# A change to a kernel

A Trainium2 kernel in Tile for eight cores. Each change is traced through the code before it is run; then its result is given, and at the end why.

## The inputs

From the reference program:

~~~python
D_MODEL = 1024
BATCH = 1
SEQ = 2048
DEPTH = 1
HEAD_DIM = 64
MIX_WIDTH = D_MODEL
FOURIER_WIDTH = MIX_WIDTH // 2
ATTN_WIDTH = MIX_WIDTH - FOURIER_WIDTH
N_FOURIER_GROUPS = FOURIER_WIDTH // HEAD_DIM
N_SLOTS = ATTN_WIDTH // HEAD_DIM
DILATED_CONFIGS = ((128, 1), (512, 4), (2048, 16))
N_CFG = len(DILATED_CONFIGS)
N_ATTN_HEADS = N_SLOTS * N_CFG
QKV_WIDTH = N_ATTN_HEADS * HEAD_DIM
IN_WIDTH = 2 * FOURIER_WIDTH + 3 * QKV_WIDTH + ATTN_WIDTH
SPLIT_POINTS = tuple(int(p) for p in np.cumsum([FOURIER_WIDTH, FOURIER_WIDTH, QKV_WIDTH, QKV_WIDTH, QKV_WIDTH]))
NORM_EPS = 1e-6
MASK_VALUE = -1e30
kernel_name = "hymba_fnet_longnet_encoder_block"
_drawn_inputs = setup_float32
def setup_float32(seed: int = 0) -> dict:
    key = jax.random.key(0)
    ks = jax.random.split(key, 7)
    x = jax.random.normal(ks[0], (BATCH, SEQ, D_MODEL), jnp.float32)
    norm_w = 1.0 + 0.02 * jax.random.normal(ks[1], (D_MODEL,), jnp.float32)
    w_in = jax.random.normal(ks[2], (D_MODEL, IN_WIDTH), jnp.float32) * D_MODEL ** -0.5
    q_norm_w = 1.0 + 0.02 * jax.random.normal(ks[3], (N_ATTN_HEADS, HEAD_DIM), jnp.float32)
    k_norm_w = 1.0 + 0.02 * jax.random.normal(ks[4], (N_ATTN_HEADS, HEAD_DIM), jnp.float32)
    w_fourier = jax.random.normal(ks[5], (N_FOURIER_GROUPS, HEAD_DIM, HEAD_DIM), jnp.float32) * HEAD_DIM ** -0.5
    w_out = jax.random.normal(ks[6], (MIX_WIDTH, D_MODEL), jnp.float32) * MIX_WIDTH ** -0.5
    return {"x": x, "norm_w": norm_w, "w_in": w_in, "q_norm_w": q_norm_w,
            "k_norm_w": k_norm_w, "w_fourier": w_fourier, "w_out": w_out}
def setup_float32(seed=0):
    import zlib
    import numpy as np
    out = dict(_drawn_inputs(seed))
    spreads = {}
    factors = {'norm_w': 5.991, 'q_norm_w': 8.0, 'k_norm_w': 8.0}
    for name, (base, spread) in spreads.items():
        noise = np.random.default_rng([zlib.crc32(name.encode()), seed]).standard_normal(out[name].shape)
        drawn = base * np.exp(spread * noise) if base else spread * noise
        out[name] = __import__('jax').numpy.asarray(drawn.astype(out[name].dtype))
    for name, factor in factors.items():
        out[name] = (out[name] * factor).astype(out[name].dtype)
    return out
def setup_inputs():
    return {k: jnp.asarray(v).astype(jnp.bfloat16) for k, v in setup_float32(0).items()}
~~~

## The kernel

This version passes the check below.

~~~python
import math
import ml_dtypes
import numpy as np
import concourse.bass as bass
from concourse import mybir
from concourse.libnrt import PhysicalAddress
from concourse.replica_groups import get_dma_mask_from_physical, logical_to_physical_core_id
BF = mybir.dt.bfloat16
FH = mybir.dt.float16
F32 = mybir.dt.float32
ACT = mybir.ActivationFunctionType
OP = mybir.AluOpType
GROUPS = [list(range(8))]
NEG = -1e30
def input_shard_spec():
    return {}
def _tables():
    p = np.arange(128)
    t = {}
    q = np.arange(128)[:, None]
    k = np.arange(256)[None, :] - 64
    rel = np.abs(k - q)
    bias = np.zeros((8, 128, 1664), np.float32)
    for s in range(8):
        for c, dil in enumerate((1, 4)):
            for v in range(3):
                b = np.where(rel <= 64, -(2.0 ** -(s + 1)) * dil * rel, NEG)
                if v == 1:
                    b[:, :64] = NEG
                if v == 2:
                    b[:, 192:] = NEG
                bias[s, :, c * 768 + v * 256:c * 768 + (v + 1) * 256] = b
        r3 = np.abs(q - np.arange(128)[None])
        bias[s, :, 1536:1664] = np.where(r3 <= 64, -(2.0 ** -(s + 1)) * 16 * r3, NEG)
    t["bias"] = bias
    cols = []
    at = {}
    def add(name, a):
        at[name] = (sum(c.shape[1] for c in cols), a.shape[1])
        cols.append(a.astype(np.float32))
    eye = np.eye(128)
    add("eye", eye)
    add("pair", ((p % 64)[:, None] == (p % 64)[None]) / 1024.0)
    add("ones", np.kron(np.eye(2), np.ones((64, 64))) / 64.0)
    add("f1m", (p // 16)[:, None] == np.arange(8)[None])
    add("f1r", (p % 16)[:, None] == np.arange(16)[None])
    add("f2m", (p // 4)[:, None] == np.arange(32)[None])
    add("f2r", (p % 4)[:, None] == np.arange(4)[None])
    add("b1m", (p % 8)[:, None] == np.arange(8)[None])
    add("b1r", (p // 8)[:, None] == np.arange(16)[None])
    add("b2m", (p % 32)[:, None] == np.arange(32)[None])
    add("b2r", (p // 32)[:, None] == np.arange(4)[None])
    kl, r = p // 16, p % 16
    k2, klc = p // 8, p % 8
    same = kl[:, None] == klc[None]
    ang = 2 * np.pi * r[:, None] * k2[None] / 16
    add("bc", np.cos(ang) * same)
    add("bs", np.sin(ang) * same)
    c64 = np.arange(64)
    a64 = 2 * np.pi * np.outer(c64, c64) / 64
    dd = np.zeros((128, 128))
    dd[:64, :64] = np.cos(a64)
    dd[:64, 64:] = -np.sin(a64)
    add("dd", dd)
    t["const"] = np.concatenate(cols, 1)
    t["at"] = at
    i = np.arange(128)
    ft = np.zeros((128, 16, 2, 128))
    for r_ in range(16):
        a = 2 * np.pi * ((16 * i + r_)[:, None] * i[None]) / 2048
        ft[:, r_, 0] = np.cos(a)
        ft[:, r_, 1] = np.sin(a)
    t["ft"] = ft
    return t
def kernel(tc, ins, outs):
    nc = tc.nc
    x = ins["x"][0]
    out = outs[0][0]
    w_in, w_out = ins["w_in"], ins["w_out"]
    T = _tables()
    bf = ml_dtypes.bfloat16
    d_bias = nc.inline_tensor(T["bias"].astype(bf), name="c_bias")
    d_const = nc.inline_tensor(T["const"].astype(bf), name="c_const")
    d_ft = nc.inline_tensor(T["ft"].astype(bf), name="c_ft")
    at = T["at"]
    ncst = T["const"].shape[1]
    d_turn = nc.dram_tensor("d_turn", [128, 16, 128], BF)
    d_v = nc.dram_tensor("d_v", [2560, 256], BF)
    with tc.sbuf_pool(name="sb", bufs=1) as sb, tc.sbuf_pool(name="wk", bufs=2) as wk, \
            tc.psum_pool(name="ps", bufs=3) as ps, tc.psum_pool(name="ps1", bufs=1) as ps1, \
            tc.psum_pool(name="ps2", bufs=2) as ps2:
        nc.scalar.add_instruction(mybir.InstLoadActFuncSet(
            name=nc.get_next_instruction_name(), engine=mybir.EngineType.Activation, act_func_set_id=6))
        pid = nc.sync.partition_id()
        def mm(*a, **k):
            tc.keep_in_program_order(nc.tensor.matmul(*a, **k))
        def tp(*a):
            tc.keep_in_program_order(nc.tensor.transpose(*a))
        xo = sb.tile([128, 4, 512], BF, name="xo")
        xv = x.rearrange("(j c i) (h f) -> c j h i f", j=4, c=8, h=2)
        def load_x(j):
            nc.sync.dma_start(out=xo[:, j, :], in_=xv[bass.ds(pid, 1), j].rearrange("a h i f -> (a h) i f"))
        cst = sb.tile([128, ncst], BF, name="cst")
        nc.scalar.dma_start(out=cst[:], in_=d_const[:, :])
        nwr = sb.tile([8, 128], BF, name="nwr")
        nc.scalar.dma_start(out=nwr[:], in_=ins["norm_w"].rearrange("(k p) -> k p", p=128))
        def C(name):
            a, n = at[name]
            return cst[:, a:a + n]
        eye = C("eye")
        def load_w(tile, slot, g):
            nc.sync.dma_start(
                out=tile[:, :, slot * 64:(slot + 1) * 64],
                in_=w_in.rearrange("(k p) f -> p k f", p=128)[:, :, bass.ds(pid * 64 + g * 512, 64)],
            )
        wt = {n: sb.tile([128, 8, 128], BF, name="w" + n) for n in "ABCG"}
        wv = sb.tile([128, 8, 256], BF, name="wv")
        bias = sb.tile([128, 1664], BF, name="bias")
        load_x(0)
        for i, g in enumerate((2, 3, 5, 6, 4, 7)):
            load_w(wt["ABC"[i // 2]], i % 2, g)
            if i in (1, 2, 3):
                load_x(i)
        hwr = sb.tile([1, 6, 64], BF, name="hwr")
        for i, n in enumerate(("q_norm_w", "k_norm_w")):
            nc.sync.dma_start(out=hwr[0:1, 3 * i:3 * i + 3, :], in_=ins[n].rearrange("(c s) d -> s c d", c=3)[bass.ds(pid, 1)])
        def load_rest(after):
            for t in (wv[0:1, 0, 0:256:64], bias[0:1, 0:1], wt["G"][0:1, 0, 0:128:64], ft[0:1, 0, 0, 0:1], wfg[0:1, 0:1], zero[0:1, 0, 0:1]):
                nc.vector.tensor_copy(out=t, in_=after.to_broadcast([1, t.shape[1]]))
            for a in (0, 2304):
                nc.sync.dma_start(out=d_v[a:a + 256, :].rearrange("(a p) c -> p a c", p=128), in_=zero[:])
            nc.sync.dma_start(out=bias[:], in_=d_bias[bass.ds(pid, 1), :, :].rearrange("a p f -> (a p) f"))
            for i, g in enumerate((8, 9, 10, 0)):
                load_w(wv, i, g)
            load_w(wt["G"], 0, 1)
            load_w(wt["G"], 1, 11)
            nc.sync.dma_start(out=ft[:], in_=d_ft[:, :, :, :])
            nc.sync.dma_start(out=wfg[:], in_=ins["w_fourier"][bass.ds(pid, 1), :, :].rearrange("a p f -> (a p) f"))
        wfg = sb.tile([64, 64], BF, name="wfg")
        zero = sb.tile([128, 2, 256], BF, name="zero")
        nc.gpsimd.memset(zero[:], 0.0)
        ft = sb.tile([128, 16, 2, 128], BF, name="ft", tag="t8")
        eps = sb.tile([128, 1], F32, name="eps")
        nc.vector.memset(eps[:], 1e-6)
        one = sb.tile([1, 1], BF, name="one")
        nc.vector.memset(one[:], 1.0)
        pw = ps1.tile([128, 8], F32, name="pw", tag="misc")
        mm(pw[:], lhsT=nwr[:], rhs=eye[0:8, 0:8], start=True, stop=True)
        nw = sb.tile([128, 8], F32, name="nw")
        nc.vector.tensor_copy(out=nw[:], in_=pw[:])
        hn = sb.tile([128, 4, 8, 512], FH, name="hn", tag="t32")
        pair = sb.tile([128, 128], F32, name="pair")
        nc.vector.tensor_copy(out=pair[:], in_=C("pair"))
        eyeh = sb.tile([128, 128], FH, name="eyeh")
        nc.vector.tensor_copy(out=eyeh[:], in_=eye)
        ss = sb.tile([128, 4], F32, name="ss")
        rs = sb.tile([128, 4], F32, name="rs")
        lnx = sb.tile([128, 4], F32, name="lnx")
        mine = sb.tile([128, 4, 8, 64], FH, name="mine", tag="t4a")
        with tc.collective(replica_groups=GROUPS, shared_outs=[hn[:]], sems=4) as cc:
            for j in range(4):
                sq = wk.tile([128, 512], F32, name="xsq", tag="wa")
                nc.vector.tensor_tensor_reduce(
                    out=sq[:], in0=xo[:, j, :], in1=xo[:, j, :], scale=1.0, scalar=0.0, op0=OP.mult, op1=OP.add,
                    accum_out=ss[:, j:j + 1])
                pm = ps1.tile([128, 1], F32, name="pm", tag="misc")
                mm(pm[:], lhsT=pair[:], rhs=ss[:, j:j + 1], start=True, stop=True)
                nc.scalar.activation(out=lnx[:, j:j + 1], in_=pm[:], func=ACT.Ln, bias=eps[:, 0:1])
                nc.scalar.activation(out=rs[:, j:j + 1], in_=lnx[:, j:j + 1], func=ACT.Exp, scale=-0.5)
                xs = wk.tile([128, 512], FH, name="xs")
                nc.vector.tensor_scalar(out=xs[:], in0=xo[:, j, :], scalar1=rs[:, j:j + 1], scalar2=None, op0=OP.mult)
                pt = ps.tile([128, 4, 128], FH, name="pt", tag="mm")
                for k in range(4):
                    tp(pt[:, k, :], xs[:, k * 128:(k + 1) * 128], eyeh[:])
                nc.vector.tensor_tensor(
                    out=mine[:, j].rearrange("p (h k) t -> p k h t", h=2), in0=pt[:].rearrange("p k (h t) -> p k h t", h=2),
                    in1=nw[:].rearrange("p (h k) -> p k h", h=2).unsqueeze(3).to_broadcast([128, 4, 2, 64]), op=OP.mult)
                inc = cc.remote_dma_broadcast_einops(
                    hn[:, j], mine[:, j].rearrange("p k t -> p (k t)"), remote_sem=cc.sems[j], repeat="R p f -> S p R f")
                cc.wait_inc(cc.sems[j], inc, acquire=[hn[:, j]])
        load_rest(mine[0:1, 3, 0, 0:1])
        hw = sb.tile([128, 3], F32, name="hw")
        def head_weights():
            ph = ps1.tile([128, 3], F32, name="ph", tag="misc")
            for a in range(3):
                for h in range(2):
                    i = (0, 1, 3, 4, 2, 5)[2 * a + h]
                    mm(ph[h * 64:(h + 1) * 64, a:a + 1], lhsT=hwr[0:1, i, :], rhs=one[:], start=True, stop=True)
            nc.vector.tensor_copy(out=hw[:], in_=ph[:])
            nc.vector.tensor_scalar(out=hw[:, 0:1], in0=ph[:, 0:1], scalar1=0.125, scalar2=None, op0=OP.mult)
            nc.vector.tensor_scalar(out=hw[0:64, 2:3], in0=ph[0:64, 2:3], scalar1=0.125, scalar2=None, op0=OP.mult)
        def hview(j):
            return hn[:, j].rearrange("p c (k t) -> p c k t", k=8)
        nat = sb.tile([128, 8, 2048], FH, name="nat", tag="big")
        natv = nat[:].rearrange("p k (j c t) -> p j k c t", j=4, c=8)
        for j in range(4):
            nc.vector.tensor_copy(out=natv[:, j], in_=hview(j).rearrange("p c k t -> p k c t"))
        qk = sb.tile([128, 2048 + 2 * 2560 + 4096], FH, name="qk", tag="qk")
        q12 = qk[:, 0:2048]
        k1 = qk[:, 2048:4608]
        k2 = qk[:, 4608:7168]
        q3 = qk[:, 7168:9216]
        k3 = qk[:, 9216:11264]
        nc.gpsimd.memset(k1[64:128, :], 0.0)
        nc.gpsimd.memset(k2[0:64, :], 0.0)
        nc.gpsimd.memset(k3[64:128, :], 0.0)
        for k, lo in ((k1, 0), (k2, 64)):
            nc.gpsimd.memset(k[lo:lo + 64, 0:256], 0.0)
            nc.gpsimd.memset(k[lo:lo + 64, 2304:2560], 0.0)
        P1 = sb.tile([128, 16, 256], BF, name="P1")
        P2 = sb.tile([128, 16, 256], BF, name="P2")
        P3 = sb.tile([128, 16, 128], BF, name="P3")
        nm = sb.tile([128, 48], F32, name="nm")
        mb = sb.tile([128, 48], BF, name="mb")
        def soft(P, col, nk, bias_at, pS, idx):
            S = wk.tile([128, 256], F32, name="S", tag="S", bufs=4)
            nc.vector.tensor_tensor_reduce(
                out=S[:, 0:nk], in0=pS[:, 0:nk], in1=bias[:, bias_at:bias_at + nk], scale=-1.0, scalar=3e38,
                op0=OP.add, op1=OP.min, accum_out=nm[:, col:col + 1])
            nc.scalar.activation(out=P[:, idx, :], in_=S[:, 0:nk], func=ACT.Exp, scale=-1.0, bias=nm[:, col:col + 1])
        def att1(b):
            pS = ps2.tile([128, 256], F32, name="pS", tag="S")
            mm(pS[:], lhsT=q12[:, b * 128:(b + 1) * 128], rhs=k1[:, 192 + b * 128:448 + b * 128], start=True, stop=True)
            soft(P1, b, 256, {0: 256, 15: 512}.get(b, 0), pS, b)
        def att2(j, r4):
            pS = ps2.tile([128, 256], F32, name="pS", tag="S")
            q0 = j * 512 + r4
            mm(pS[:], lhsT=q12[:, q0:q0 + 509:4], rhs=k2[:, q0:q0 + 1021:4], start=True, stop=True)
            soft(P2, 16 + j * 4 + r4, 256, 768 + {0: 256, 3: 512}.get(j, 0), pS, j * 4 + r4)
        def att3(r):
            pS = ps2.tile([128, 256], F32, name="pS", tag="S")
            mm(pS[:, 0:128], lhsT=q3[:, r::16], rhs=k3[:, r::16], start=True, stop=True)
            soft(P3, 32 + r, 128, 1536, pS, r)
        def proj(wn, j, mid=None):
            pp = ps.tile([128, 512], F32, name="pp", tag="mm")
            for k in range(8):
                if k == 6 and mid:
                    mid()
                mm(pp[:], lhsT=wt[wn][:, k, :], rhs=hview(j)[:, :, k, :], start=(k == 0), stop=(k == 7))
            return pp
        ones_b = C("ones")
        def finish(j, a, pp, sq):
            pn = ps1.tile([128, 512], F32, name="pn", tag="misc")
            mm(pn[:], lhsT=ones_b, rhs=sq[:], start=True, stop=True)
            ln = wk.tile([128, 512], F32, name="ln", tag="wb")
            nc.scalar.activation(out=ln[:], in_=pn[:], func=ACT.Ln, bias=eps[:, 0:1])
            rr = wk.tile([128, 512], F32, name="rr", tag="wc")
            nc.scalar.activation(out=rr[:], in_=ln[:], func=ACT.Exp, scale=-0.5)
            t0 = j * 512
            parts = [
                [(q12[:, t0:t0 + 512], 0, 128)],
                [(k1[0:64, 256 + t0:768 + t0], 0, 64), (k2[64:128, 256 + t0:768 + t0], 64, 128)],
                [(q3[:, t0:t0 + 512], 0, 128), (k3[0:64, t0:t0 + 512], 64, 128)],
            ][a]
            for dst, lo, hi in parts:
                nc.vector.scalar_tensor_tensor(
                    out=dst, in0=pp[lo:hi, :], scalar=hw[lo:hi, a:a + 1], in1=rr[lo:hi, :], op0=OP.mult, op1=OP.mult)
        todo = []
        def score():
            if todo:
                f, *args = todo.pop(0)
                f(*args)
        def last(p):
            if p:
                finish(*p)
            if p is None:
                head_weights()
            score()
        prev = None
        for j in range(4):
            for a, wn in enumerate("ABC"):
                pp = proj(wn, j, lambda: last(prev))
                sq = wk.tile([128, 512], BF, name="sq")
                nc.scalar.activation(out=sq[:], in_=pp[:], func=ACT.Square)
                prev = (j, a, pp, sq)
            todo += [(att1, b) for b in range(4 * j - 1, 4 * j + 3) if b >= 0]
            if j:
                todo += [(att2, j - 1, r4) for r4 in range(4)]
        todo += [(att1, 15)] + [(att2, 3, r4) for r4 in range(4)] + [(att3, r) for r in range(16)]
        finish(*prev)
        wo = sb.tile([128, 8, 1024], BF, name="wo", tag="qk")
        V1 = sb.tile([128, 17, 128], BF, name="V1")
        V2 = sb.tile([128, 20, 128], BF, name="V2")
        V3 = sb.tile([128, 16, 128], BF, name="V3")
        U = sb.tile([128, 16, 64], BF, name="U")
        for v in (V1, V2, V3):
            nc.gpsimd.memset(v[:, :, 0:64], 1.0)
        VS = sb.tile([128, 16, 256], BF, name="VS")
        for g in range(8):
            pv = ps.tile([128, 2, 256], F32, name="pv", tag="mm")
            for b in range(2):
                t0 = (g * 2 + b) * 128
                score()
                for k in range(8):
                    if k in (3, 6):
                        score()
                    mm(pv[:, b, :], lhsT=nat[:, k, t0:t0 + 128], rhs=wv[:, k, :], start=(k == 0), stop=(k == 7))
            (nc.vector.tensor_copy)(out=VS[:, g * 2:g * 2 + 2, :], in_=pv[:])
            if g % 2:
                t0 = 256 + (g - 1) * 256
                nc.sync.dma_start(out=d_v[t0:t0 + 512, :].rearrange("(b p) c -> p b c", p=128), in_=VS[:, g * 2 - 2:g * 2 + 2, :])
        d_mid = d_v[256:2304, :].rearrange("(p r) c -> p r c", r=16)
        nc.sync.dma_start(out=U[:], in_=d_mid[:, :, 192:256])
        nc.sync.dma_start(out=V1[:, :, 64:128], in_=d_v[192:2368, 0:64].rearrange("(b p) c -> p b c", p=128))
        for j in range(5):
            nc.sync.dma_start(out=V2[:, j * 4:j * 4 + 4, 64:128], in_=d_v[j * 512:j * 512 + 512, 64:128].rearrange("(p r) c -> p r c", r=4))
        nc.sync.dma_start(out=V3[:, :, 64:128], in_=d_mid[:, :, 128:192])
        while todo:
            score()
        wov = w_out.rearrange("(s g d) f -> s d g f", s=2, d=64)
        for s in range(2):
            tc.keep_in_program_order(nc.sync.dma_start(out=wo[s * 64:(s + 1) * 64, :, :], in_=wov[s]))
        sg = sb.tile([128, 4, 512], BF, name="sg")
        def gate(j):
            pp = proj("G", j)
            e1 = wk.tile([128, 512], F32, name="e1", tag="wa")
            nc.scalar.activation(out=e1[:], in_=pp[:], func=ACT.Exp, scale=-1.0)
            e2 = wk.tile([128, 512], F32, name="e2", tag="wb")
            nc.scalar.activation(out=e2[:], in_=e1[:], func=ACT.Ln, bias=1.0)
            e3 = wk.tile([128, 512], F32, name="e3", tag="wc")
            nc.scalar.activation(out=e3[:], in_=e2[:], func=ACT.Exp, scale=-1.0)
            nc.vector.tensor_tensor(out=sg[:, j, :], in0=pp[:], in1=e3[:], op=OP.mult)
        gate(0)
        nc.vector.tensor_scalar(out=mb[:], in0=nm[:], scalar1=-1.0, scalar2=None, op0=OP.mult)
        l1 = sb.tile([128, 16, 8], BF, name="l1")
        nc.vector.tensor_tensor(
            out=l1[:], in0=mb[:, 0:16].unsqueeze(2).to_broadcast([128, 16, 8]),
            in1=C("f1m").unsqueeze(1).to_broadcast([128, 16, 8]), op=OP.mult)
        l2 = sb.tile([128, 4, 4, 32], BF, name="l2")
        for r4 in range(4):
            nc.vector.tensor_tensor(
                out=l2[:, r4], in0=mb[:, 16 + r4:32:4].unsqueeze(2).to_broadcast([128, 4, 32]),
                in1=C("f2m").unsqueeze(1).to_broadcast([128, 4, 32]), op=OP.mult)
        pl = ps1.tile([128, 2, 16], F32, name="pl", tag="misc")
        mm(pl[:, 0, :], lhsT=l1[:].rearrange("p b i -> p (b i)"), rhs=C("f1r"), start=True, stop=False, skip_group_check=True)
        for r4 in range(4):
            mm(pl[:, 1, r4::4], lhsT=l2[:, r4].rearrange("p j i -> p (j i)"), rhs=C("f2r"), start=False, stop=(r4 == 3), skip_group_check=True)
        mt = sb.tile([128, 16], F32, name="mt")
        nc.vector.tensor_tensor(out=mt[:], in0=pl[:, 0, :], in1=mb[:, 32:48], op=OP.max)
        M = sb.tile([128, 16], BF, name="M")
        nc.vector.tensor_tensor(out=M[:], in0=pl[:, 1, :], in1=mt[:], op=OP.max)
        b1 = sb.tile([128, 8, 16], BF, name="b1")
        nc.vector.tensor_tensor(
            out=b1[:], in0=M[:].unsqueeze(1).to_broadcast([128, 8, 16]),
            in1=C("b1m").unsqueeze(2).to_broadcast([128, 8, 16]), op=OP.mult)
        b2 = sb.tile([128, 4, 32, 4], BF, name="b2")
        for r4 in range(4):
            nc.vector.tensor_tensor(
                out=b2[:, r4], in0=M[:, r4::4].unsqueeze(1).to_broadcast([128, 32, 4]),
                in1=C("b2m").unsqueeze(2).to_broadcast([128, 32, 4]), op=OP.mult)
        gate(1)
        pb = ps1.tile([128, 2, 16], F32, name="pb", tag="misc")
        mm(pb[:, 0, :], lhsT=b1[:].rearrange("p i r -> p (i r)"), rhs=C("b1r"), start=True, stop=False, skip_group_check=True)
        for r4 in range(4):
            mm(pb[:, 1, r4::4], lhsT=b2[:, r4].rearrange("p i q -> p (i q)"), rhs=C("b2r"), start=False, stop=(r4 == 3), skip_group_check=True)
        dm = sb.tile([128, 48], F32, name="dm")
        nc.vector.scalar_tensor_tensor(
            out=dm[:, 0:32], in0=nm[:, 0:32], scalar=-1.0, in1=pb[:].rearrange("p a b -> p (a b)"), op0=OP.mult, op1=OP.subtract)
        nc.vector.scalar_tensor_tensor(
            out=dm[:, 32:48], in0=nm[:, 32:48], scalar=-1.0, in1=M[:], op0=OP.mult, op1=OP.subtract)
        wc = sb.tile([128, 48], F32, name="wc")
        nc.scalar.activation(out=wc[:], in_=dm[:], func=ACT.Exp)
        gate(2)
        gate(3)
        def scale(P, i, col, eng):
            w = wc[:, col:col + 1]
            if eng == "A":
                nc.scalar.activation(out=P[:, i, :], in_=P[:, i, :], func=ACT.Copy, scale=w)
            else:
                e = nc.vector if eng == "D" else nc.gpsimd
                e.tensor_scalar(out=P[:, i, :], in0=P[:, i, :], scalar1=w, scalar2=None, op0=OP.mult)
        for i in range(16):
            scale(P3, i, 32 + i, "D")
        for i in range(16):
            scale(P1, i, i, "D")
            scale(P2, i, 16 + i, "AAGA"[i % 4])
        PT = sb.tile([128, 80, 128], BF, name="PT", tag="big")
        P1T = PT[:, 0:32].rearrange("p (b h) q -> p b h q", h=2)
        P2T = PT[:, 32:64].rearrange("p (b h) q -> p b h q", h=2)
        P3T = PT[:, 64:80]
        n = 0
        def evac(dst, src):
            nonlocal n
            n += 1
            if n % 2:
                nc.vector.tensor_copy(out=dst, in_=src)
            else:
                nc.scalar.copy(out=dst, in_=src)
        def trans3(g):
            pt = ps2.tile([128, 8, 128], BF, name="pT", tag="S")
            for b in range(8):
                tp(pt[:, b, :], P3[:, g * 8 + b, :], eye)
            evac(P3T[:, g * 8:(g + 1) * 8, :], pt[:])
        def trans(g):
            for P, PTx in ((P1, P1T), (P2, P2T)):
                pt = ps2.tile([128, 4, 2, 128], BF, name="pT", tag="S")
                for b in range(4):
                    for h in range(2):
                        tp(pt[:, b, h, :], P[:, g * 4 + b, h * 128:(h + 1) * 128], eye)
                evac(PTx[:, g * 4:(g + 1) * 4], pt[:])
        G = sb.tile([128, 16, 128], BF, name="G", tag="t4b")
        def fourier1(g):
            pg = ps.tile([128, 4, 2, 64], F32, name="pg", tag="mm")
            for b in range(4):
                r = g * 4 + b
                for z in range(2):
                    mm(pg[:, b, z, :], lhsT=ft[:, r, z, :], rhs=U[:, r, :], start=True, stop=True)
            nc.vector.tensor_copy(out=G[:, g * 4:(g + 1) * 4, :], in_=pg[:].rearrange("p b z c -> p b (z c)"))
        trans3(0)
        trans3(1)
        for g in range(4):
            fourier1(g)
        nc.sync.dma_start(out=d_turn[:, :, :], in_=G[:])
        GT = sb.tile([128, 16, 192], BF, name="GT", tag="t6")
        for kl in range(8):
            nc.sync.dma_start(out=GT[kl * 16:(kl + 1) * 16, :, 64:192], in_=d_turn.rearrange("(kh kl) r c -> kl kh r c", kl=8)[kl].rearrange("kh r c -> r kh c"))
        nc.vector.tensor_scalar(out=GT[:, :, 0:64], in0=GT[:, :, 128:192], scalar1=-1.0, scalar2=None, op0=OP.mult)
        trans(0)
        trans(1)
        pwm = ps1.tile([128, 64], F32, name="pwm", tag="misc")
        mm(pwm[:], lhsT=C("dd")[0:64, :], rhs=wfg[:], start=True, stop=True)
        wm = sb.tile([128, 64], BF, name="wm")
        nc.vector.tensor_scalar(out=wm[:], in0=pwm[:], scalar1=1.0 / math.sqrt(2048 * 64), scalar2=None, op0=OP.mult)
        PQ = sb.tile([128, 2048], BF, name="PQ", tag="t4b")
        for be in range(4):
            pq = ps.tile([128, 512], F32, name="pq", tag="mm")
            pqv = pq[:].rearrange("p (k2 h kl) -> p k2 h kl", k2=16, h=4)
            for h in range(4):
                kh = 4 * be + h
                for z, (lo, tab) in enumerate(((64, "bc"), (0, "bs"))):
                    mm(pqv[:, :, h, :], lhsT=GT[:, kh, lo:lo + 128], rhs=C(tab).rearrange("p (k2 kl) -> p k2 kl", k2=16),
                                     start=(h == 0 and z == 0), stop=(h == 3 and z == 1), skip_group_check=True)
            nc.vector.tensor_copy(out=PQ[:].rearrange("p (k2 g f) -> p g k2 f", k2=16, g=4)[:, be], in_=pq[:].rearrange("p (k2 f) -> p k2 f", k2=16))
        y = sb.tile([128, 4, 512], BF, name="y")
        for j in range(4):
            pf = ps.tile([64, 512], F32, name="pf", tag="mm")
            mm(pf[:], lhsT=wm[:], rhs=PQ[:, j * 512:(j + 1) * 512], start=True, stop=True)
            nc.vector.tensor_tensor(out=y[0:64, j, :], in0=pf[:], in1=sg[0:64, j, :], op=OP.mult)
        yg = sb.tile([128, 4, 8, 64], BF, name="yg", tag="t8")
        fin = sb.tile([128, 4, 512], BF, name="fin", tag="t4a")
        allo = sb.tile([128, 4, 8, 512], BF, name="allo", tag="t32")
        outv = out.rearrange("(j c i) f -> j i c f", j=4, c=8)
        trans(2)
        trans(3)
        with tc.collective(replica_groups=GROUPS, shared_outs=[yg[:], allo[:]], sems=8) as cc:
            def pv(j):
                po = ps2.tile([128, 512], F32, name="po", tag="O")
                ops = []
                for r in range(16):
                    ops.append((po[:, r::16], V3[:, r, :], P3T[:, r, j * 32:(j + 1) * 32]))
                for b in range(4):
                    for h in range(2):
                        ops.append((po[:, b * 128:(b + 1) * 128], V1[:, 4 * j + b + h, :], P1T[:, 4 * j + b, h, :]))
                for r4 in range(4):
                    for h in range(2):
                        ops.append((po[:, r4::4], V2[:, (j + h) * 4 + r4, :], P2T[:, 4 * j + r4, h, :]))
                for i, (o_, l_, r_) in enumerate(ops):
                    mm(o_, lhsT=l_, rhs=r_, start=(i == 0), stop=(i == len(ops) - 1), skip_group_check=True)
                ld = wk.tile([64, 512], F32, name="ld", tag="wb")
                nc.scalar.activation(out=ld[:], in_=po[0:64, :], func=ACT.Ln)
                rd = wk.tile([128, 512], F32, name="rd", tag="wc")
                nc.scalar.activation(out=rd[64:128, :], in_=ld[:], func=ACT.Exp, scale=-1.0)
                ya = wk.tile([128, 512], F32, name="ya", tag="wa")
                nc.vector.tensor_tensor(out=ya[64:128, :], in0=po[64:128, :], in1=rd[64:128, :], op=OP.mult)
                nc.vector.tensor_tensor(out=y[64:128, j, :], in0=ya[64:128, :], in1=sg[64:128, j, :], op=OP.mult)
                inc = cc.remote_dma_broadcast_einops(
                    yg[:, j], y[:, j, :].rearrange("p (c t) -> p c t", c=8), remote_sem=cc.sems[j], rearrange="R p S f -> S p R f")
                cc.wait_inc(cc.sems[j], inc, acquire=[yg[:, j]])
            def project(j):
                pr = ps.tile([128, 512], F32, name="pr", tag="mm")
                for R in range(8):
                    for h in range(2):
                        mm(pr[h * 64:(h + 1) * 64, :], lhsT=yg[:, j, R, :], rhs=wo[:, R, h * 512:(h + 1) * 512],
                                         start=(R == 0), stop=(R == 7), skip_group_check=True)
                nc.vector.tensor_tensor(out=fin[:, j, :], in0=pr[:], in1=xo[:, j, :], op=OP.add)
                for arm in tc.SwitchCoreId([mybir.EngineType.Pool]):
                    base = arm.logical - arm.logical % 8
                    rank = arm.logical % 8
                    phys = [logical_to_physical_core_id(base + r, arm.node_id_4) for r in range(8)]
                    root = PhysicalAddress.from_phys(phys[0], node_id=arm.node_id_4)
                    if rank:
                        cc.remote_dma(
                            allo[:, j, rank, :], fin[:, j, :], remote_sem=cc.sems[4 + j], pid=root.pnc, routing_id=root.rid,
                            dma_engine_mask=get_dma_mask_from_physical(phys[rank], phys[0]))
                    else:
                        n = sum(get_dma_mask_from_physical(p_, phys[0]).bit_count() for p_ in phys[1:])
                        cc.wait_inc(cc.sems[4 + j], n, acquire=[allo[:, j]])
            for step in (pv, 0), (pv, 1), (project, 0), (pv, 2), (project, 1), (pv, 3), (project, 2), (project, 3):
                step[0](step[1])
        with tc.If(pid == 0):
            for j in range(4):
                for h in range(2):
                    nc.sync.dma_start(out=outv[j, :, 0, h * 512:(h + 1) * 512], in_=fin[h * 64:(h + 1) * 64, j, :])
                    nc.sync.dma_start(out=outv[j, :, 1:8, h * 512:(h + 1) * 512], in_=allo[h * 64:(h + 1) * 64, j, 1:8])
~~~

## The check

Each version is built for the chip and then run in the instruction-level simulator with its race detector on. The run must end, and the outputs must be finite and agree with the reference within bounds. A version can fail by a data race, a semaphore race, a deadlock, NaN or inf, wrong values, a read of memory that it has not written, or a refusal by the build. The simulator fills memory that was never written with NaN and refuses most reads of bytes that still belong to an earlier tile. Tile gives a tile its slot at its first write; tiles of one tag take their slots in the order in which the code first writes them, while other ready work may be reordered; a deadlock over slots is found when the kernel is built.

## Change 1, to the kernel above

~~~diff
--- before.py
+++ after.py
@@ -158,26 +158,37 @@
         lnx = sb.tile([128, 4], F32, name="lnx")
         mine = sb.tile([128, 4, 8, 64], FH, name="mine", tag="t4a")
         with tc.collective(replica_groups=GROUPS, shared_outs=[hn[:]], sems=4) as cc:
-            for j in range(4):
+            def pin(ins):
+                tc.keep_in_program_order(ins)
+            def square(j):
                 sq = wk.tile([128, 512], F32, name="xsq", tag="wa")
-                nc.vector.tensor_tensor_reduce(
+                pin(nc.vector.tensor_tensor_reduce(
                     out=sq[:], in0=xo[:, j, :], in1=xo[:, j, :], scale=1.0, scalar=0.0, op0=OP.mult, op1=OP.add,
-                    accum_out=ss[:, j:j + 1])
+                    accum_out=ss[:, j:j + 1]))
+            def normalise(j):
                 pm = ps1.tile([128, 1], F32, name="pm", tag="misc")
                 mm(pm[:], lhsT=pair[:], rhs=ss[:, j:j + 1], start=True, stop=True)
                 nc.scalar.activation(out=lnx[:, j:j + 1], in_=pm[:], func=ACT.Ln, bias=eps[:, 0:1])
                 nc.scalar.activation(out=rs[:, j:j + 1], in_=lnx[:, j:j + 1], func=ACT.Exp, scale=-0.5)
                 xs = wk.tile([128, 512], FH, name="xs")
-                nc.vector.tensor_scalar(out=xs[:], in0=xo[:, j, :], scalar1=rs[:, j:j + 1], scalar2=None, op0=OP.mult)
+                pin(nc.vector.tensor_scalar(out=xs[:], in0=xo[:, j, :], scalar1=rs[:, j:j + 1], scalar2=None, op0=OP.mult))
                 pt = ps.tile([128, 4, 128], FH, name="pt", tag="mm")
                 for k in range(4):
                     tp(pt[:, k, :], xs[:, k * 128:(k + 1) * 128], eyeh[:])
-                nc.vector.tensor_tensor(
+                return pt
+            def send(j, pt):
+                pin(nc.vector.tensor_tensor(
                     out=mine[:, j].rearrange("p (h k) t -> p k h t", h=2), in0=pt[:].rearrange("p k (h t) -> p k h t", h=2),
-                    in1=nw[:].rearrange("p (h k) -> p k h", h=2).unsqueeze(3).to_broadcast([128, 4, 2, 64]), op=OP.mult)
+                    in1=nw[:].rearrange("p (h k) -> p k h", h=2).unsqueeze(3).to_broadcast([128, 4, 2, 64]), op=OP.mult))
                 inc = cc.remote_dma_broadcast_einops(
                     hn[:, j], mine[:, j].rearrange("p k t -> p (k t)"), remote_sem=cc.sems[j], repeat="R p f -> S p R f")
                 cc.wait_inc(cc.sems[j], inc, acquire=[hn[:, j]])
+            square(0)
+            for j in range(4):
+                pt = normalise(j)
+                if j < 3:
+                    square(j + 1)
+                send(j, pt)
         load_rest(mine[0:1, 3, 0, 0:1])
         hw = sb.tile([128, 3], F32, name="hw")
         def head_weights():
@@ -201,12 +212,12 @@
         k2 = qk[:, 4608:7168]
         q3 = qk[:, 7168:9216]
         k3 = qk[:, 9216:11264]
-        nc.gpsimd.memset(k1[64:128, :], 0.0)
-        nc.gpsimd.memset(k2[0:64, :], 0.0)
-        nc.gpsimd.memset(k3[64:128, :], 0.0)
+        tc.keep_in_program_order(nc.gpsimd.memset(k1[64:128, :], 0.0))
+        tc.keep_in_program_order(nc.gpsimd.memset(k2[0:64, :], 0.0))
+        tc.keep_in_program_order(nc.gpsimd.memset(k3[64:128, :], 0.0))
         for k, lo in ((k1, 0), (k2, 64)):
-            nc.gpsimd.memset(k[lo:lo + 64, 0:256], 0.0)
-            nc.gpsimd.memset(k[lo:lo + 64, 2304:2560], 0.0)
+            tc.keep_in_program_order(nc.gpsimd.memset(k[lo:lo + 64, 0:256], 0.0))
+            tc.keep_in_program_order(nc.gpsimd.memset(k[lo:lo + 64, 2304:2560], 0.0))
         P1 = sb.tile([128, 16, 256], BF, name="P1")
         P2 = sb.tile([128, 16, 256], BF, name="P2")
         P3 = sb.tile([128, 16, 128], BF, name="P3")
@@ -266,6 +277,25 @@
             if p is None:
                 head_weights()
             score()
+        V1 = sb.tile([128, 17, 128], BF, name="V1")
+        V2 = sb.tile([128, 20, 128], BF, name="V2")
+        V3 = sb.tile([128, 16, 128], BF, name="V3")
+        U = sb.tile([128, 16, 64], BF, name="U")
+        for v in (V1, V2, V3):
+            tc.keep_in_program_order(nc.gpsimd.memset(v[:, :, 0:64], 1.0))
+        VS = sb.tile([128, 16, 256], BF, name="VS")
+        def values(j, slots):
+            for g in (2 * j, 2 * j + 1):
+                pv = ps.tile([128, 2, 256], F32, name="pv", tag="mm")
+                for b in range(2):
+                    t0 = (g * 2 + b) * 128
+                    for k in range(8):
+                        if k in slots:
+                            score()
+                        mm(pv[:, b, :], lhsT=nat[:, k, t0:t0 + 128], rhs=wv[:, k, :], start=(k == 0), stop=(k == 7))
+                nc.vector.tensor_copy(out=VS[:, g * 2:g * 2 + 2, :], in_=pv[:])
+            t0 = 256 + j * 512
+            nc.sync.dma_start(out=d_v[t0:t0 + 512, :].rearrange("(b p) c -> p b c", p=128), in_=VS[:, 4 * j:4 * j + 4, :])
         prev = None
         for j in range(4):
             for a, wn in enumerate("ABC"):
@@ -273,55 +303,44 @@
                 sq = wk.tile([128, 512], BF, name="sq")
                 nc.scalar.activation(out=sq[:], in_=pp[:], func=ACT.Square)
                 prev = (j, a, pp, sq)
+            finish(*prev)
+            prev = ()
             todo += [(att1, b) for b in range(4 * j - 1, 4 * j + 3) if b >= 0]
             if j:
                 todo += [(att2, j - 1, r4) for r4 in range(4)]
-        todo += [(att1, 15)] + [(att2, 3, r4) for r4 in range(4)] + [(att3, r) for r in range(16)]
-        finish(*prev)
-        wo = sb.tile([128, 8, 1024], BF, name="wo", tag="qk")
-        V1 = sb.tile([128, 17, 128], BF, name="V1")
-        V2 = sb.tile([128, 20, 128], BF, name="V2")
-        V3 = sb.tile([128, 16, 128], BF, name="V3")
-        U = sb.tile([128, 16, 64], BF, name="U")
-        for v in (V1, V2, V3):
-            nc.gpsimd.memset(v[:, :, 0:64], 1.0)
-        VS = sb.tile([128, 16, 256], BF, name="VS")
-        for g in range(8):
-            pv = ps.tile([128, 2, 256], F32, name="pv", tag="mm")
-            for b in range(2):
-                t0 = (g * 2 + b) * 128
-                score()
-                for k in range(8):
-                    if k in (3, 6):
-                        score()
-                    mm(pv[:, b, :], lhsT=nat[:, k, t0:t0 + 128], rhs=wv[:, k, :], start=(k == 0), stop=(k == 7))
-            (nc.vector.tensor_copy)(out=VS[:, g * 2:g * 2 + 2, :], in_=pv[:])
-            if g % 2:
-                t0 = 256 + (g - 1) * 256
-                nc.sync.dma_start(out=d_v[t0:t0 + 512, :].rearrange("(b p) c -> p b c", p=128), in_=VS[:, g * 2 - 2:g * 2 + 2, :])
+            if j == 3:
+                todo += [(att1, 15)] + [(att2, 3, r4) for r4 in range(4)] + [(att3, r) for r in range(16)]
+            values(j, (2, 4, 6) if j == 3 else (3, 6))
         d_mid = d_v[256:2304, :].rearrange("(p r) c -> p r c", r=16)
         nc.sync.dma_start(out=U[:], in_=d_mid[:, :, 192:256])
         nc.sync.dma_start(out=V1[:, :, 64:128], in_=d_v[192:2368, 0:64].rearrange("(b p) c -> p b c", p=128))
         for j in range(5):
             nc.sync.dma_start(out=V2[:, j * 4:j * 4 + 4, 64:128], in_=d_v[j * 512:j * 512 + 512, 64:128].rearrange("(p r) c -> p r c", r=4))
         nc.sync.dma_start(out=V3[:, :, 64:128], in_=d_mid[:, :, 128:192])
-        while todo:
-            score()
+        wo = sb.tile([128, 8, 1024], BF, name="wo", tag="qk")
         wov = w_out.rearrange("(s g d) f -> s d g f", s=2, d=64)
         for s in range(2):
             tc.keep_in_program_order(nc.sync.dma_start(out=wo[s * 64:(s + 1) * 64, :, :], in_=wov[s]))
         sg = sb.tile([128, 4, 512], BF, name="sg")
-        def gate(j):
-            pp = proj("G", j)
+        gh = sb.tile([128, 4, 512], BF, name="gh")
+        def gate(j, slots=()):
+            pp = ps.tile([128, 512], F32, name="pp", tag="mm")
+            for k in range(8):
+                if k in slots:
+                    score()
+                mm(pp[:], lhsT=wt["G"][:, k, :], rhs=hview(j)[:, :, k, :], start=(k == 0), stop=(k == 7))
+            nc.vector.tensor_copy(out=gh[:, j, :], in_=pp[:])
+        def silu(j):
             e1 = wk.tile([128, 512], F32, name="e1", tag="wa")
-            nc.scalar.activation(out=e1[:], in_=pp[:], func=ACT.Exp, scale=-1.0)
+            nc.scalar.activation(out=e1[:], in_=gh[:, j, :], func=ACT.Exp, scale=-1.0)
             e2 = wk.tile([128, 512], F32, name="e2", tag="wb")
             nc.scalar.activation(out=e2[:], in_=e1[:], func=ACT.Ln, bias=1.0)
             e3 = wk.tile([128, 512], F32, name="e3", tag="wc")
             nc.scalar.activation(out=e3[:], in_=e2[:], func=ACT.Exp, scale=-1.0)
-            nc.vector.tensor_tensor(out=sg[:, j, :], in0=pp[:], in1=e3[:], op=OP.mult)
-        gate(0)
-        nc.vector.tensor_scalar(out=mb[:], in0=nm[:], scalar1=-1.0, scalar2=None, op0=OP.mult)
+            nc.gpsimd.tensor_tensor(out=sg[:, j, :], in0=gh[:, j, :], in1=e3[:], op=OP.mult)
+        gate(0, (0, 1, 3, 4, 6, 7))
+        gate(1, (0, 1, 3, 4, 6, 7))
+        nc.vector.tensor_scalar(out=mb[:, 0:32], in0=nm[:, 0:32], scalar1=-1.0, scalar2=None, op0=OP.mult)
         l1 = sb.tile([128, 16, 8], BF, name="l1")
         nc.vector.tensor_tensor(
             out=l1[:], in0=mb[:, 0:16].unsqueeze(2).to_broadcast([128, 16, 8]),
@@ -335,6 +354,9 @@
         mm(pl[:, 0, :], lhsT=l1[:].rearrange("p b i -> p (b i)"), rhs=C("f1r"), start=True, stop=False, skip_group_check=True)
         for r4 in range(4):
             mm(pl[:, 1, r4::4], lhsT=l2[:, r4].rearrange("p j i -> p (j i)"), rhs=C("f2r"), start=False, stop=(r4 == 3), skip_group_check=True)
+        while todo:
+            score()
+        nc.vector.tensor_scalar(out=mb[:, 32:48], in0=nm[:, 32:48], scalar1=-1.0, scalar2=None, op0=OP.mult)
         mt = sb.tile([128, 16], F32, name="mt")
         nc.vector.tensor_tensor(out=mt[:], in0=pl[:, 0, :], in1=mb[:, 32:48], op=OP.max)
         M = sb.tile([128, 16], BF, name="M")
@@ -348,7 +370,7 @@
             nc.vector.tensor_tensor(
                 out=b2[:, r4], in0=M[:, r4::4].unsqueeze(1).to_broadcast([128, 32, 4]),
                 in1=C("b2m").unsqueeze(2).to_broadcast([128, 32, 4]), op=OP.mult)
-        gate(1)
+        gate(2)
         pb = ps1.tile([128, 2, 16], F32, name="pb", tag="misc")
         mm(pb[:, 0, :], lhsT=b1[:].rearrange("p i r -> p (i r)"), rhs=C("b1r"), start=True, stop=False, skip_group_check=True)
         for r4 in range(4):
@@ -360,7 +382,6 @@
             out=dm[:, 32:48], in0=nm[:, 32:48], scalar=-1.0, in1=M[:], op0=OP.mult, op1=OP.subtract)
         wc = sb.tile([128, 48], F32, name="wc")
         nc.scalar.activation(out=wc[:], in_=dm[:], func=ACT.Exp)
-        gate(2)
         gate(3)
         def scale(P, i, col, eng):
             w = wc[:, col:col + 1]
@@ -373,12 +394,12 @@
             scale(P3, i, 32 + i, "D")
         for i in range(16):
             scale(P1, i, i, "D")
-            scale(P2, i, 16 + i, "AAGA"[i % 4])
+            scale(P2, i, 16 + i, "AAGAGAAG"[i % 8])
         PT = sb.tile([128, 80, 128], BF, name="PT", tag="big")
         P1T = PT[:, 0:32].rearrange("p (b h) q -> p b h q", h=2)
         P2T = PT[:, 32:64].rearrange("p (b h) q -> p b h q", h=2)
         P3T = PT[:, 64:80]
-        n = 0
+        n = nb = 0
         def evac(dst, src):
             nonlocal n
             n += 1
@@ -386,14 +407,18 @@
                 nc.vector.tensor_copy(out=dst, in_=src)
             else:
                 nc.scalar.copy(out=dst, in_=src)
+        def bank(shape):
+            nonlocal nb
+            nb += 1
+            return ps2.tile(shape, BF, name="pT", tag="SO"[nb % 2])
         def trans3(g):
-            pt = ps2.tile([128, 8, 128], BF, name="pT", tag="S")
+            pt = bank([128, 8, 128])
             for b in range(8):
                 tp(pt[:, b, :], P3[:, g * 8 + b, :], eye)
             evac(P3T[:, g * 8:(g + 1) * 8, :], pt[:])
         def trans(g):
             for P, PTx in ((P1, P1T), (P2, P2T)):
-                pt = ps2.tile([128, 4, 2, 128], BF, name="pT", tag="S")
+                pt = bank([128, 4, 2, 128])
                 for b in range(4):
                     for h in range(2):
                         tp(pt[:, b, h, :], P[:, g * 4 + b, h * 128:(h + 1) * 128], eye)
@@ -405,22 +430,26 @@
                 r = g * 4 + b
                 for z in range(2):
                     mm(pg[:, b, z, :], lhsT=ft[:, r, z, :], rhs=U[:, r, :], start=True, stop=True)
-            nc.vector.tensor_copy(out=G[:, g * 4:(g + 1) * 4, :], in_=pg[:].rearrange("p b z c -> p b (z c)"))
-        trans3(0)
-        trans3(1)
-        for g in range(4):
-            fourier1(g)
-        nc.sync.dma_start(out=d_turn[:, :, :], in_=G[:])
-        GT = sb.tile([128, 16, 192], BF, name="GT", tag="t6")
-        for kl in range(8):
-            nc.sync.dma_start(out=GT[kl * 16:(kl + 1) * 16, :, 64:192], in_=d_turn.rearrange("(kh kl) r c -> kl kh r c", kl=8)[kl].rearrange("kh r c -> r kh c"))
-        nc.vector.tensor_scalar(out=GT[:, :, 0:64], in0=GT[:, :, 128:192], scalar1=-1.0, scalar2=None, op0=OP.mult)
-        trans(0)
-        trans(1)
+            nc.scalar.copy(out=G[:, g * 4:(g + 1) * 4, :], in_=pg[:].rearrange("p b z c -> p b (z c)"))
         pwm = ps1.tile([128, 64], F32, name="pwm", tag="misc")
         mm(pwm[:], lhsT=C("dd")[0:64, :], rhs=wfg[:], start=True, stop=True)
         wm = sb.tile([128, 64], BF, name="wm")
         nc.vector.tensor_scalar(out=wm[:], in0=pwm[:], scalar1=1.0 / math.sqrt(2048 * 64), scalar2=None, op0=OP.mult)
+        for g in range(4):
+            fourier1(g)
+        for h in range(2):
+            nc.sync.dma_start(out=d_turn[:, h * 8:h * 8 + 8, :], in_=G[:, h * 8:h * 8 + 8, :])
+        GT = sb.tile([128, 16, 192], BF, name="GT", tag="t6")
+        for kl in range(8):
+            (nc.scalar if kl % 2 else nc.sync).dma_start(
+                out=GT[kl * 16:(kl + 1) * 16, :, 64:192], in_=d_turn.rearrange("(kh kl) r c -> kl kh r c", kl=8)[kl].rearrange("kh r c -> r kh c"))
+        for j in range(4):
+            silu(j)
+        trans3(0)
+        trans3(1)
+        nc.vector.tensor_scalar(out=GT[:, :, 0:64], in0=GT[:, :, 128:192], scalar1=-1.0, scalar2=None, op0=OP.mult)
+        for g in range(4):
+            trans(g)
         PQ = sb.tile([128, 2048], BF, name="PQ", tag="t4b")
         for be in range(4):
             pq = ps.tile([128, 512], F32, name="pq", tag="mm")
@@ -440,8 +469,6 @@
         fin = sb.tile([128, 4, 512], BF, name="fin", tag="t4a")
         allo = sb.tile([128, 4, 8, 512], BF, name="allo", tag="t32")
         outv = out.rearrange("(j c i) f -> j i c f", j=4, c=8)
-        trans(2)
-        trans(3)
         with tc.collective(replica_groups=GROUPS, shared_outs=[yg[:], allo[:]], sems=8) as cc:
             def pv(j):
                 po = ps2.tile([128, 512], F32, name="po", tag="O")
@@ -485,7 +512,7 @@
                     else:
                         n = sum(get_dma_mask_from_physical(p_, phys[0]).bit_count() for p_ in phys[1:])
                         cc.wait_inc(cc.sems[4 + j], n, acquire=[allo[:, j]])
-            for step in (pv, 0), (pv, 1), (project, 0), (pv, 2), (project, 1), (pv, 3), (project, 2), (project, 3):
+            for step in (pv, 0), (pv, 1), (pv, 2), (project, 0), (pv, 3), (project, 1), (project, 2), (project, 3):
                 step[0](step[1])
         with tc.If(pid == 0):
             for j in range(4):
~~~

### Trace

1. Hunks in order.
- Norm loop: split into `square`, `normalise`, `send`, with DVE instructions pinned; touches tags `wa`, `misc`, `mm`, and `ss`, `mine`.
- Pad memsets of `k1`, `k2`, `k3` are pinned on Pool.
- `V1`, `V2`, `V3`, `U`, `VS` are created earlier; `values(j, slots)` replaces the g loop.
- `finish(*prev); prev = ()` at the end of each j; the score queue is refilled differently.
- `wo` (tag `qk`) is written before the last scores.
- New untagged tile `gh` [128,4,512] BF; `gate` split into `gate` and `silu`; `sg` is written by Pool.
- `mb` negated in two pieces, columns 0:32 and 32:48.
- P2 scaling pattern changes; `bank` alternates tags `S` and `O`.
- G evacuated by ACT, `d_turn` written in halves, half the GT loads on the scalar queue, `trans` moved up.
- Step order of `pv` and `project` changes.

2. Norm loop. DVE order is square 0, xs 0, square 1, send 0, xs 1, square 2, send 1, up to xs 3, send 3. Does any pinned instruction wait on a later one? xs j needs `rs` j, which needs `ss` j from square j, earlier in the order. send j needs the four transposes of xs j. `xsq` has two slots and nothing reads it again; `pt` has three. The `mine` column that `load_rest` reads is written by send 3, ahead of the call. No loop of waits.

3. `prev`. At j=0, a=0 it is None, so `last` calls `head_weights`; `hw` is thus written before the first `finish`. At j=1, a=0 it is `()`: `if p` is false and `p is None` is false, so only `score()` runs. The tail for a=2 is the explicit `finish(*prev)`, before that j's scores are queued, so their K and Q columns are traced first.

4. Score count. After j=0, 3 are queued and `values(0)` has 2·2·2 = 8 slots, leaving 0. j=1 queues 4+4 = 8 and pops 8; j=2 the same. j=3 queues 8+21 = 29 and pops 2·2·3 = 12, leaving 17: att2(3,3) and sixteen att3. `gate(0)` pops 6, `gate(1)` pops 6, `while todo` pops 5. Total 3+8+8+12+17 = 48, as wanted.

5. Is `nm` complete when read? `mb[:, 0:32]` is formed after both gates, and att2(3,3) is the first pop in `gate(0)`, so columns 0 to 31 are written. `mb[:, 32:48]` follows `while todo`, and `mt` reads it after that.

6. `wo` against `qk`. The DMA into `wo` is traced while 17 scores still have to read `q12`, `k2`, `q3`, `k3`. Can it overwrite them? A tile's release depends on all its accessors, so `wo` waits for all 48 scores. Can that wait close a loop? The scores need `bias` and `qk`, both loaded earlier, and nothing from the sync queue behind `wo`. If `keep_in_program_order` chains only within one engine, there is no cycle; if it chained sync against PE, the pinned `wo` DMA would precede the att3 matmuls it waits for. The printed lines do not show which, so this remains a possibility and not a finding.

7. `values`. `nat` is filled for all four j beforehand, and `wv` by `load_rest`. Each j stores 512 rows at 256+512j: 256, 768, 1280, 1792, ending at 2304. Rows 0:256 and 2304:2560 come from `zero`. The V loads follow in code, and tracked dependencies order them.

8. New operands. `gh` is copied from PSUM by DVE; Pool then reads `gh` and `e3`, both SBUF, so the ban on Pool touching PSUM is kept. `gh[:, j]` is written by `gate(j)` for j=0..3 before `silu(j)`, and `sg` is written before `y` uses it. ACT copying `pg` from PSUM into SBUF is legal.

9. PSUM. `ps` has one tag with 3 banks, `ps1` has 1, `ps2` has `S` 2 and `O` 2: 8 banks, full and unchanged. A `pT` tile is 8·128·2 = 2048 bytes, one bank. `pl` holds `misc` across the last five scores, which only use `S`, so that wait is harmless.

10. SBUF, because `gh` adds a tile with its own slot. Bytes per partition, padded to 32, for pool `sb`:
- xo 4096, cst 888·2 → 1792, nwr 256, four w 8192, wv 4096, bias 3328, hwr 768, wfg 128, zero 1024: 23680.
- t8 8192, eps, one, nw 96, t32 32768, pair 512, eyeh 256, ss, rs, lnx 96, t4a 4096, hw 32: 46048, running 69728.
- big 32768, qk 22528, P1, P2, P3 20480, nm and mb 288: 76064, running 145792.
- V1 4352, V2 5120, V3 4096, U 2048, VS 8192, sg 4096: 27904, running 173696.
- l1 256, l2 1024, mt 64, M 32, b1 256, b2 1024, dm and wc 384: 3040, running 176736.
- t4b 4096, t6 6144, wm 128, y 4096: 14464, running 191200.
Pool `wk`: wa, wb, wc 2·2048 each = 12288, xs 2048, S 4·1024 = 4096, sq 2048: 20480.
Old total 211680. The Trainium skill's SBUF page gives 224 KiB less 16 KiB of descriptor scratch, about 208 KiB = 212992, so the old kernel fits with 1312 bytes left, in accord with its passing.

11. New total: `gh` costs 4·512·2 = 4096, giving 215776, which is 2784 above 212992. Is anything removed to pay for it? `e1`, `e2`, `e3` keep their tags; `V*` and `VS` only move; no tile disappears and none shrinks. `gh` carries no `tag=`, and its default tag is its own name, so it shares nothing. The overrun stands if the scratch is reserved at that size.

12. Remaining places. `pwm` moves ahead of the Fourier matmuls, after `pb` is read by `dm`. The two halves of `d_turn` precede all GT loads, and the GT negation follows them. In the new step order each `project(j)` still follows `pv(j)`. None of these adds a fault.

13. Forecast: the fault met first is at the build, where the SBUF pools no longer fit by 2784 bytes. The remaining doubt is that the limit is stated only approximately; behind it stands the unshown scope of the pin on the `wo` DMA.

Verdict before the run: the build refuses it (chance of passing: 33 in 100).

### Result

The version was refused by the build.

~~~text
ValueError: Not enough space for pool "wk" with 20 kb per partition, max_allocated=0 in MemoryType.SB. There was 17.125 kb per partition left
Pool allocated at kernel.py:102
~~~

## Trying a fix

Step 11 found this. Pool `wk` asks for its 20 kb (20480 bytes), but 17.125 kb (17536) is left: 2944 bytes short, against the predicted 2784. The added 4096-byte `gh` overruns it; `sg` can hold the gate values until `silu` overwrites them.

~~~diff
--- before.py
+++ after.py
@@ -323,5 +323,5 @@
             tc.keep_in_program_order(nc.sync.dma_start(out=wo[s * 64:(s + 1) * 64, :, :], in_=wov[s]))
         sg = sb.tile([128, 4, 512], BF, name="sg")
-        gh = sb.tile([128, 4, 512], BF, name="gh")
+        gh = sg
         def gate(j, slots=()):
             pp = ps.tile([128, 512], F32, name="pp", tag="mm")
~~~

Dropping the second tile frees 4096 bytes against a shortage of 2944, so 1152 remain. `silu(j)` reads `gh[:, j, :]` for `e1` before Pool overwrites the same elements in place, and `e3` depends on `e1`, so values hold. The new in-place Pool multiply is a small risk. The larger risk is hidden behind the build error: the pinned `wo` DMA precedes scores that still read `qk`, which could deadlock if pins bind across engines. Chance of passing: 66 in 100.

The patched version passed the check.

The run confirms that the pools fit again and that multiplying in place gives right values; the patched version was not run on a chip. It cures the fault. Each row of `gh` is one row of `sg`, and `silu(j)` already wrote `sg` only after `e1` and `e3`, so it adds no order and gives up only the separate buffer. The deadlock that the forecast feared did not appear.

## Why change 1 failed

A tile without `tag=` takes a slot under its own name, and the slots of all pools in SBUF share one space per partition. Before the change there was no `gh`: `gate` formed its product straight from `pp` in PSUM into `sg`, and the pools fitted, with 1152 bytes to spare.

On a chip. The build refuses this version, so no program exists and nothing reaches a chip.

The trace in hindsight. The forecast was right, by the right cause; steps 10 and 11 decided it. The tile totals recount exactly: 191200, 195296 and 20480. The limit was off. The 17536 bytes left beside 195296 make 212832, which is 160 below the assumed 212992; what takes the 160 is not printed.

Step 10, "the old kernel fits with 1312 bytes left", should be 1152. Step 13, "no longer fit by 2784 bytes", should be 2944.

Step 6 left open whether the pin on the `wo` DMA chains across engines into a cycle. The patched version keeps that pin ahead of the same 17 scores and builds, so it closes no loop. The doubt was about the builder, and step 6 rightly marked it as open.

To carry over. When a change adds a tag, a slot or a larger tile to a nearly full SBUF, add every tag's slots in bytes for all pools together, because 4 KiB can be more than what is left. One way out is an existing tile that is large enough and whose values are not needed while the new tile's are. With `sg` and `gh` the first write of each `sg[:, j, :]` comes in the very instruction that reads `gh[:, j, :]` last, element by element, so one buffer can serve both.
